# A change to a kernel

A Trainium2 kernel in raw Bass. Each change is traced through the code before it is run; then its result is given, and at the end why.

## The inputs

From the reference program:

~~~python
D_MODEL = 1024
BATCH = 1
SEQ = 512
DEPTH = 1
DEC_BATCH = 8
DEC_SEQ = 4
PAST_LEN = 4096
PAGE_SIZE = 128
H_A = 4
DV_A = D_MODEL // H_A
DK_A = DV_A // 2
CHUNK = 64
F_BIAS_LO = 3.0
F_BIAS_HI = 6.0
V_DIM = 128
H_B = D_MODEL // V_DIM
NOPE_DIM = 128
ROPE_DIM = 64
Q_LORA = 256
KV_LORA = 128
ROPE_THETA = 10000.0
Q_BLOCK = 128
SM_SCALE = (NOPE_DIM + ROPE_DIM) ** -0.5
D_FF = 2816
EPS = 1e-6
POOL_NUM = 5
POOL_DEN = 4
IN_SPLITS = (H_A * DK_A, H_A * DK_A, H_A * DV_A, H_A, H_A, H_A * DV_A, Q_LORA, KV_LORA, ROPE_DIM, D_MODEL, D_MODEL)
IN_COLS = 2 * H_A * DK_A + 2 * H_A * DV_A + 2 * H_A + Q_LORA + KV_LORA + ROPE_DIM + 2 * D_MODEL
kernel_name = "mlstm_mla_macaron_sandwich_step"
~~~

The reference program's inputs, by name, type and shape:

~~~text
x_prompt: float32 [1, 512, 1024]
x_sample: float32 [8, 4, 1024]
cache_kv_latent: float32 [1, 320, 128, 128]
cache_k_rope: float32 [1, 320, 128, 64]
state_mlstm_C: float32 [1, 8, 4, 256, 128]
state_mlstm_n: float32 [1, 8, 4, 128]
state_mlstm_m: float32 [1, 8, 4]
page_table: int32 [8, 32]
norm_ffn1_pre: float32 [1, 1024]
norm_ffn1_post: float32 [1, 1024]
w_ffn1_gu: float32 [1, 1024, 5632]
w_ffn1_down: float32 [1, 2816, 1024]
norm_mix_pre: float32 [1, 1024]
norm_mix_post: float32 [1, 1024]
w_in: float32 [1, 1024, 5576]
b_gates: float32 [1, 8]
w_uq: float32 [1, 256, 1536]
norm_q_lat: float32 [1, 256]
norm_kv_lat: float32 [1, 128]
w_uk: float32 [1, 128, 8, 128]
w_uv: float32 [1, 128, 8, 128]
norm_mlstm_h: float32 [1, 1024]
w_out: float32 [1, 1024, 1024]
norm_ffn2_pre: float32 [1, 1024]
norm_ffn2_post: float32 [1, 1024]
w_ffn2_gu: float32 [1, 1024, 5632]
w_ffn2_down: float32 [1, 2816, 1024]
~~~

## The kernel

This version passes the check below. Parts that the changes do not touch are left out, as marked.

~~~python
from contextlib import ExitStack
import concourse.bass as bass
from concourse import mybir
F32 = mybir.dt.float32
F32R = mybir.dt.float32r
I32 = mybir.dt.int32
ACT = mybir.ActivationFunctionType
ALU = mybir.AluOpType
AX = mybir.AxisListType
P = 128
D = 1024
KD = D // P
SEQ = 512
NB, TS = 8, 4
NS = NB * TS
T = SEQ + NS
HT = T // 2
FF = 2816
KF = FF // P
HA, DK, DV = 4, 128, 256
HB = 8
ROPE = 64
PAST, PAGE = 4096, 128
NPG = PAST // PAGE
NG = NB // 4
NCH = NPG // 4
EPS = 1e-6
SM = float(128 + ROPE) ** -0.5
DKS = float(DK) ** -0.5
NEG = -1e30
NT = SEQ // P
HT_T = HB * TS
SBUF_START, SBUF_END = 16512, 229344
UNIT = 11 * P
STAGE = {}
# ... lines 36 to 41 left out
ORDER = list(STAGE)
UNITS = _u
V_F1PRE, V_F1POST, V_MPRE, V_MPOST, V_F2PRE, V_F2POST, V_HN = (8 * i for i in range(7))
V_CQ, V_CKV, V_BI, V_BF = 56, 58, 59, 60
NV = 61
K_ID, K_PERM, K_MT, K_MQ, K_COS, K_SIN, K_BM, K_SMQ, K_SEL, K_SMT, K_OH = (
    0, 128, 256, 384, 512, 512 + T, 512 + 2 * T, 768 + 2 * T, 832 + 2 * T, 1344 + 2 * T, 1376 + 2 * T)
NK = K_OH + NB
class Ring:
    def __init__(self, banks):
        self.banks, self.n, self.at = banks, 0, {}
    def plan(self, names, trips=1):
        names = list(names)
        assert trips == 1 or len(names) % 2 == 0
        for k, name in enumerate(names):
            assert name not in self.at
            self.at[name] = (self.n + k, len(names))
        self.n += len(names) * trips
    def index(self, name, trip):
        first, per = self.at[name]
        return first + per * trip if isinstance(trip, int) else trip * per + first
    def bank(self, name):
        return self.banks[self.at[name][0] % 2]
    def earlier(self, name, trip=0):
        k = self.index(name, trip)
        return None if isinstance(k, int) and k < 2 else k - 1
    def filled(self, name, trip=0):
        return self.index(name, trip) + 1
    def taken(self, name, trip=0):
        return self.index(name, trip) + 1
def layer(nc, xT, w_gu1, w_dn1, w_in, w_out, w_gu2, w_dn2, w_pair, w_uv, vecs_d, consts_d, c0, m0_d, pages_d,
          lat_t, rope_t, lat, yT, ckv_out, kr_out, pC_out, pm_out, sC_out, sm_out):
    x_mid = nc.dram_tensor("x_mid", (P, KD, T), F32, kind="Internal").ap()
    weights = {"gu1": w_gu1, "dn1": w_dn1, "in": w_in, "out": w_out, "gu2": w_gu2, "dn2": w_dn2}
    with ExitStack() as ctx:
        def sem(name):
            return ctx.enter_context(nc.semaphore(name))
        cursor = [SBUF_START]
        def size(shape):
            n = 4
            for s in shape[1:]:
                n *= s
            return (n + 31) // 32 * 32
        def at(name, shape, where, dt=F32):
            assert where + size(shape) <= SBUF_END, (name, where + size(shape) - SBUF_END)
            return nc.alloc_sbuf_tensor_at(name, shape, dt, offset=where)
        def put(name, shape, dt=F32):
            t = at(name, shape, cursor[0], dt)
            cursor[0] += size(shape)
            return t
# ... lines 92 to 94 left out
        GT_AT = cursor[0]
        gt = put("gt", [P, 2, T])
        SG_AT = cursor[0]
# ... lines 98 to 108 left out
        X_AT = cursor[0]
        xhi = put("x_hi", [P, KD, T], F32R)
        XL_AT = cursor[0]
        xlo = put("x_lo", [P, KD, T], F32R)
        y_ffn = at("y_ffn", [P, KD, T], XL_AT)
        Z_AT = cursor[0]
# ... lines 115 to 117 left out
        cursor[0] = Z_AT
        qk = put("qk", [P, 2 * HA, T])
        V_AT = cursor[0]
# ... lines 121 to 125 left out
        krT = put("krT", [P, T])
        L_AT = cursor[0]
# ... lines 128 to 135 left out
        PT_AT = cursor[0]
# ... lines 137 to 150 left out
        cursor[0] = X_AT
        vtok = put("vtok", [P, NT + 1, HA, 257])
        ckvtok = put("ckvtok", [P, NT + 1, P])
        consts = put("consts", [P, NK])
        assert cursor[0] <= Z_AT, cursor[0] - Z_AT
        olat = at("olat", [P, HB, T], Z_AT)
        y_mix = at("y_mix", [P, KD, T], V_AT)
        kt = at("kt", [P, 4, SEQ], V_AT)
        vt = at("vt", [P, 4, SEQ], V_AT + 4 * 4 * SEQ)
        pr = at("pr", [P, NT, SEQ], V_AT)
        prT = at("prT", [P, 2, SEQ], V_AT + 4 * 4 * SEQ)
        cursor[0] = L_AT
        s_all = [put("s0", [P, PAST + NS]), at("s1", [P, PAST + NS], X_AT)]
        ktr = put("ktr", [ROPE, 4, SEQ])
        PAIR_END = cursor[0]
        qlat_s = put("qlat_s", [P, NB, HT_T])
        qrope_s = put("qrope_s", [ROPE, NB, HT_T])
        ptab = put("ptab", [1, NB * NPG], I32)
        sst = put("sst", [P, 32])
        pnn = put("pnn", [P, NS])
        ptnn = put("ptnn", [NS, P])
        wuv = put("wuv", [P, HB * P])
        cursor[0] = L_AT
# ... lines 174 to 177 left out
        qr = put("qr", [P, T])
# ... lines 179 to 183 left out
        acc = [ctx.enter_context(nc.psum_tensor(f"acc{i}", [P, 2, 512], F32)) for i in range(2)]
        A = Ring([ctx.enter_context(nc.psum_tensor(f"bank_a{i}", [P, 512], F32)) for i in range(2)])
        V = Ring([ctx.enter_context(nc.psum_tensor(f"bank_v{i}", [P, 512], F32)) for i in range(2)])
# ... lines 187 to 226 left out
        st_landed, st_out = [sem(f"st_landed{i}") for i in range(2)], [sem(f"st_out{i}") for i in range(2)]
        small_out = sem("small_out")
        mlstm_out = sem("mlstm_out")
        pair_landed, qr_ready, qs_done = sem("pair_landed"), sem("qr_ready"), sem("qs_done")
        mx_ready, ex_ready, inv_ready, pr_ready = sem("mx_ready"), sem("ex_ready"), sem("inv_ready"), sem("pr_ready")
        ptab_landed, wuv_landed = sem("ptab_landed"), sem("wuv_landed")
        kt_landed, vt_landed = [sem(f"kt_landed{j}") for j in range(4)], [sem(f"vt_landed{j}") for j in range(4)]
        kt_used, vt_used = sem("kt_used"), sem("vt_used")
        smx_ready, sex_ready, pn_ready, pnn_ready, so_read = (
            sem("smx_ready"), sem("sex_ready"), sem("pn_ready"), sem("pnn_ready"), sem("so_read"))
        mg_ready = sem("mg_ready")
        ident, perm = consts[:, K_ID:K_ID + P], consts[:, K_PERM:K_PERM + P]
        mask_st, mask_qk = consts[:, K_MT:K_MT + P], consts[:, K_MQ:K_MQ + P]
# ... lines 240 to 244 left out
        NORM = dict(f1pre=0, f1post=1, mpre=2, mpost=3, f2pre=4, f2post=5)
        def f32(ap):
            return ap.bitcast(F32)
        def halves(ap):
            return ap.rearrange("p (a t) -> p a t", a=2)
        def one(ap, i):
            return ap[bass.ds(i, 1)].rearrange("a p n -> (a p) n")
        def trips(eng, n, body):
            body(0)
            with eng.Fori(1, n - 1) as i:
                body(i)
            body(n - 1)
        def col(t, i, n=1):
            if isinstance(i, int):
                return t[:, i, :]
            return t[:, bass.ds(i, 1), :].rearrange("p a t -> p (a t)")
        block = ctx.enter_context(nc.Block())
        @block.sync
        def _(sp):
            sp.dma_start(x[:], xT).then_inc(in_landed, 16)
            sp.dma_start(vecs[:], vecs_d).then_inc(in_landed, 16)
            def weight_units(name, u, n):
                first, _, tiles, _, _ = STAGE[name]
                for j in range(n):
                    if not isinstance(u, int) or first + u + j >= 2:
                        sp.wait_ge(w_split, u + (first + j - 1))
                    src = weights[name][u + j] if isinstance(u, int) else one(weights[name], u + j)
                    sp.dma_start(raw[:, j % 2, 0:tiles * P], src).then_inc(w_landed[j % 2], 16)
            def weight_stage(name, start=0):
                n = STAGE[name][1]
                if start:
                    weight_units(name, start, 4 - start)
                elif name == "gu1":
                    weight_units(name, 0, 4)
                lo = 1 if start or name == "gu1" else 0
                with sp.Fori(lo, n // 4) as i:
                    weight_units(name, 4 * i, 4)
# ... lines 282 to 295 left out
            sp.wait_ge(lat_ready, 1)
            sp.dma_start(ckv_out, ckvT[:]).then_inc(small_out, 16)
            sp.dma_start(kr_out, krT[0:ROPE, :]).then_inc(small_out, 16)
            sp.wait_ge(row_sums, 1)
            sp.dma_start(pm_out, sml[0:4, 49:50]).then_inc(small_out, 16)
            sp.dma_start(sm_out, sml[0:4, 56:64]).then_inc(small_out, 16)
            for h in range(HA):
                sp.wait_ge(v_read, V.taken(f"u{h}{NB - 1}"))
                sp.dma_start(sC_out[h], st[:, h % 2, :]).then_inc(st_out[h % 2], 16)
                if h + 2 < HA:
                    sp.wait_ge(st_out[h % 2], 16 * (h // 2 + 1))
                    sp.dma_start(st[:, h % 2, :], c0[h + 2]).then_inc(st_landed[h % 2], 16)
            sp.dma_start(pC_out, pC[:]).then_inc(small_out, 16)
            sp.wait_ge(small_out, 16 * 5)
            for s in range(2):
                sp.wait_ge(st_out[s], 32)
            sp.wait_ge(mlstm_out, 1)
            sp.dma_start(ptab[:], pages_d).then_inc(ptab_landed, 16)
            sp.dma_start(wuv[:], w_uv).then_inc(wuv_landed, 16)
            sp.dma_start(wp[:], w_pair[0]).then_inc(pair_landed, 16)
            with sp.Fori(1, HB // 2) as hp:
                sp.wait_ge(a_ready, A.filled("ql11", hp + -1))
                sp.dma_start(wp[:], one(w_pair, hp)).then_inc(pair_landed, 16)
            sp.wait_ge(ptab_landed, 16)
            sp.wait_ge(v_read, V.taken("o1", HB // 2 - 1))
            sp.wait_ge(qs_done, HB)
            def keys(g, c):
                for j in range(4):
                    if not (g == 0 and isinstance(c, int)):
                        if j < 3:
                            sp.wait_ge(kt_used, c * 3 + (3 * NCH * g + j - 2))
                        else:
                            sp.wait_ge(a_ready, c + A.index(f"S{g}0", 0))
                    for q in range(4):
                        p = sp.value_load(ptab[0:1, bass.ds(c * 4 + ((4 * g + j) * NPG + q), 1)] if not isinstance(c, int)
                                          else ptab[0:1, (4 * g + j) * NPG + q:(4 * g + j) * NPG + q + 1],
                                          min_val=0, max_val=lat.shape[0] - 1)
                        sp.dma_start(kt[:, j, q * PAGE:(q + 1) * PAGE], one(lat_t, p)).then_inc(kt_landed[j], 16)
                        sp.dma_start(ktr[:, j, q * PAGE:(q + 1) * PAGE], one(rope_t, p)).then_inc(kt_landed[j], 16)
            def values(g, c):
                for j in range(4):
                    if not (g == 0 and isinstance(c, int)):
                        sp.wait_ge(vt_used, c * 4 + (4 * NCH * g + j - 3))
                    for q in range(4):
                        p = sp.value_load(ptab[0:1, bass.ds(c * 4 + ((4 * g + j) * NPG + q), 1)] if not isinstance(c, int)
                                          else ptab[0:1, (4 * g + j) * NPG + q:(4 * g + j) * NPG + q + 1],
                                          min_val=0, max_val=lat.shape[0] - 1)
                        sp.dma_start(vt[:, j, q * PAGE:(q + 1) * PAGE], one(lat, p)).then_inc(vt_landed[j], 16)
            for load in (keys, values):
                load(0, 0)
                with sp.Fori(1, NCH) as c:
                    load(0, c)
                with sp.Fori(0, NCH) as c:
                    load(1, c)
            weight_stage("out", 2)
            sp.wait_ge(x_split, 3 * KD)
            sp.dma_start(x[:], x_mid).then_inc(x_back, 16)
            weight_stage("gu2")
            weight_stage("dn2")
            sp.wait_ge(x_new, 3 * KD)
            sp.dma_start(yT, x[:]).then_inc(x_out, 16)
            sp.wait_ge(x_out, 16)
        @block.tensor
        def _(pe):
            def bank_a(name, trip=0):
                if A.earlier(name, trip) is not None:
                    pe.wait_ge(a_read, A.earlier(name, trip))
                return A.bank(name)
            def bank_v(name, trip=0):
                if V.earlier(name, trip) is not None:
                    pe.wait_ge(v_read, V.earlier(name, trip))
                return V.bank(name)
            def unit(U, slot, G, pair, hi, lo, tiles, first, last, ready=None, ready_at=0):
                pe.wait_ge(w_split, U + 1)
                if first and (not isinstance(G, int) or G >= 2):
# ... lines 371 to 381 left out
            def sum_squares(norm):
                pe.wait_ge(sq_added, KD * (NORM[norm] + 1))
                for a in range(2):
                    b = bank_a(f"{norm}{a}")
                    nc.tensor.matmul(b[:, 0:HT], ones[:], accq[:, a * HT:(a + 1) * HT],
                                     start=True, stop=True).then_inc(a_ready, 1)
            def dense(name, norm, x_at):
                u0, n, _, g0, _ = STAGE[name]
                def body(i):
                    for j in range(4):
                        start = isinstance(i, int) and i == 0 and j == 0
                        unit(4 * i + (u0 + j), j % 2, 4 * i + (g0 + j), j % 2, xhi, xlo, range(KD), True, True,
                             x_split if start else None, x_at)
                        if start and norm:
                            sum_squares(norm)
# ... lines 397 to 401 left out
            def down(name, h_at):
                u0, n, _, g0, _ = STAGE[name]
                def body(i):
                    for j in range(4):
                        start = isinstance(i, int) and i == 0 and j < 2
                        unit(4 * i + (u0 + j), j % 2, 2 * i + (g0 + j // 2), j // 2, hhi, hlo,
                             range(11 * (j % 2), 11 * (j % 2) + 11), j % 2 == 0, j % 2 == 1,
                             h_ready if start else None, h_at + 11 * (j % 2))
                trips(pe, n // 4, body)
            def blocks(b, srcs):
                at_col = 0
                for src in srcs:
                    r, c = src.shape
                    ins = nc.tensor.transpose(b[0:c, at_col:at_col + r], src, ident[0:r, 0:r])
                    at_col += r
                return ins
            def tiles_of(t):
                return [t[:, i * P:(i + 1) * P] for i in range(NT)]
# ... lines 420 to 425 left out
            for a in range(2):
                nc.tensor.matmul(bank_a(f"lat{a}")[:, 0:HT], ones[:], sq[:, 0, a * HT:(a + 1) * HT],
                                 start=True, stop=True).then_inc(a_ready, 1)
            pe.wait_ge(lat_sq, 3)
            for a in range(2):
                b = bank_a(f"latq{a}")
                nc.tensor.matmul(b[:, 0:HT], ones[:], sq[:, 1, a * HT:(a + 1) * HT], start=True, stop=False)
                nc.tensor.matmul(b[:, 0:HT], ones[:], sg[:, 0, a * HT:(a + 1) * HT],
                                 start=False, stop=True).then_inc(a_ready, 1)
            pe.wait_ge(c_landed, 32)
            for a in range(2):
                nc.tensor.matmul(bank_v(f"kr{a}")[0:ROPE, 0:HT], perm[0:ROPE, 0:ROPE],
                                 kraw[0:ROPE, a * HT:(a + 1) * HT], start=True, stop=True).then_inc(v_ready, 1)
            for v in range(2 * HA):
                blocks(bank_a(f"v{v}"), tiles_of(vT[:, v, :])).then_inc(a_ready, 1)
# ... lines 441 to 452 left out
            for h in range(HA):
                nc.tensor.matmul(bank_a(f"bm{h}")[:, 0:SEQ], sel[:, h, :], rows2[:, 0:SEQ],
                                 start=True, stop=True).then_inc(a_ready, 1)
                b = bank_a(f"bs{h}")
                nc.tensor.matmul(b[:, 0:NS], sel[:, h, :], rows2[:, SEQ:T], start=True, stop=True)
                nc.tensor.matmul(b[:, NS:72], sel[:, h, :], sml[0:4, 0:40], start=True, stop=True).then_inc(a_ready, 1)
                blocks(bank_a(f"kt{h}"), tiles_of(qk[:, HA + h, :])).then_inc(a_ready, 1)
                nc.tensor.transpose(bank_a(f"kts{h}")[0:NS, 0:P], qk[:, HA + h, SEQ:T], ident).then_inc(a_ready, 1)
                for j in range(NT):
                    nc.tensor.matmul(bank_v(f"s{h}{j}")[:, 0:SEQ - j * P], qk[:, HA + h, j * P:(j + 1) * P],
                                     qk[:, h, j * P:SEQ], start=True, stop=True).then_inc(v_ready, 1)
                nc.tensor.matmul(bank_v(f"ss{h}")[0:NS, 0:NS], qk[:, HA + h, SEQ:T], qk[:, h, SEQ:T],
                                 start=True, stop=True).then_inc(v_ready, 1)
                for i in range(NT):
                    pe.wait_ge(v_read, V.taken(f"s{h}{i}"))
# ... lines 468 to 480 left out
                ins.then_inc(v_ready, 1)
                pe.wait_ge(a_read, A.taken(f"kt{h}"))
                b = bank_v(f"pc{h}")
                for i in range(NT):
# ... lines 485 to 487 left out
                for r in range(NB):
                    nc.tensor.matmul(bank_v(f"u{h}{r}")[:, 0:257], akb[:, r, :], vtok[0:NS, NT, h, :],
                                     start=True, stop=True).then_inc(v_ready, 1)
                pe.wait_ge(hs_ready, h + 1)
                for a in range(2):
# ... lines 493 to 496 left out
            with pe.Fori(0, HB // 2) as hp:
# ... lines 498 to 505 left out
                for a in range(2):
                    pe.wait_ge(a_read, A.taken(f"q2{a}", hp))
                    nc.tensor.matmul(bank_v(f"rot{a}", hp)[:, 0:HT], perm, qrx[:, a * HT:(a + 1) * HT],
                                     start=True, stop=True).then_inc(v_ready, 1)
                for e in range(2):
                    for a in range(2):
                        b = bank_a(f"ql{e}{a}", hp)
                        nc.tensor.matmul(b[:, 0:HT], wp[:, 768 + e * P:768 + (e + 1) * P], qn[:, e, a * HT:(a + 1) * HT],
                                         start=True, stop=True).then_inc(a_ready, 1)
                pe.wait_ge(a_read, A.taken("ql11", hp))
                pe.wait_ge(qr_ready, hp * 2 + 2)
                for e in range(2):
                    for i in range(NT):
# ... lines 519 to 521 left out
                        nc.tensor.matmul(b[:, 0:(i + 1) * P], qr[ROPE * e:ROPE * (e + 1), i * P:(i + 1) * P],
                                         krT[ROPE * e:ROPE * (e + 1), 0:(i + 1) * P],
                                         start=False, stop=True).then_inc(a_ready, 1)
                    o = bank_v(f"o{e}", hp)
                    for i in range(NT):
# ... lines 527 to 533 left out
                    ins.then_inc(v_ready, 1)
            pe.wait_ge(qs_done, HB)
            for g in range(NG):
                with pe.Fori(0, NCH // 2) as i:
                    for s in range(2):
                        b = bank_a(f"S{g}{s}", i)
                        for j in range(4):
                            pe.wait_ge(kt_landed[j], i * 256 + 128 * (NCH * g + s + 1))
                            r = b[j * HT_T:(j + 1) * HT_T, :]
                            nc.tensor.matmul(r, qlat_s[:, 4 * g + j, :], kt[:, j, :], start=True, stop=False)
                            ins = nc.tensor.matmul(r, qrope_s[:, 4 * g + j, :], ktr[:, j, :], start=False, stop=True)
                            if j < 3:
                                ins.then_inc(kt_used, 1)
                        ins.then_inc(a_ready, 1)
                b = bank_a(f"new{g}")
                for j in range(4):
                    r = b[j * HT_T:(j + 1) * HT_T, 0:NS]
                    nc.tensor.matmul(r, qlat_s[:, 4 * g + j, :], ckvT[:, SEQ:T], start=True, stop=False)
                    ins = nc.tensor.matmul(r, qrope_s[:, 4 * g + j, :], krT[0:ROPE, SEQ:T], start=False, stop=True)
                ins.then_inc(a_ready, 1)
            for g in range(NG):
                o = [acc[j // 2][:, j % 2, 0:HT_T] for j in range(4)]
                pe.wait_ge(pnn_ready, g + 1)
                nc.tensor.transpose(bank_a(f"nt{g}")[0:NS, 0:P], pnn[:], ident).then_inc(a_ready, 1)
                pe.wait_ge(a_read, A.taken(f"nt{g}"))
# ... lines 559 to 565 left out
                def chunk_pair(i, last):
                    for s in range(2):
                        pe.wait_ge(pn_ready, i * 2 + (NCH * g + s + 1))
                        blocks(bank_a(f"p{g}{s}", i), tiles_of(pn[:, s, :])).then_inc(a_ready, 1)
                    for s in range(2):
                        pe.wait_ge(a_read, A.taken(f"p{g}{s}", i))
                        for j in range(4):
                            pe.wait_ge(vt_landed[j], i * 128 + 64 * (NCH * g + s + 1))
                            for q in range(4):
                                ins = nc.tensor.matmul(o[j], vt[:, j, q * P:(q + 1) * P],
                                                       ptn[:, s, q * P + j * HT_T:q * P + (j + 1) * HT_T],
                                                       start=False, stop=last and s == 1 and q == 3)
                            ins.then_inc(vt_used, 1)
                with pe.Fori(0, NCH // 2 - 1) as i:
                    chunk_pair(i, False)
                chunk_pair(NCH // 2 - 1, True)
            pe.wait_ge(wuv_landed, 16)
            pe.wait_ge(so_read, 4 * NG)
            for h in range(HB):
                for a in range(2):
                    nc.tensor.matmul(bank_v(f"y{h}{a}")[:, 0:HT], wuv[:, h * P:(h + 1) * P],
                                     olat[:, h, a * HT:(a + 1) * HT], start=True, stop=True).then_inc(v_ready, 1)
            dense("out", None, 2 * KD)
            sum_squares("mpost")
# ... lines 590 to 593 left out
        def _(act):
            own = [0]
            def link(ins):
                own[0] += 1
                ins.then_inc(achain, 1)
                act.wait_ge(achain, own[0])
            def hi_part(U, slot, tiles):
                act.wait_ge(w_landed[slot], (U // 2 if isinstance(U, int) else U[0]) * 16 + 16)
                if not isinstance(U, int) or U >= 2:
                    act.wait_ge(w_used, (U if isinstance(U, int) else U[1]) - 1)
                nc.scalar.activation(whi[:, slot, 0:tiles * P], raw[:, slot, 0:tiles * P], ACT.Copy)\
                    .then_inc(w_hi, 1)
            def next_unit(name, i, j, n):
                first, units, tiles, _, _ = STAGE[name]
                if isinstance(i, int) and 4 * i + j + 1 == units:
                    if name == ORDER[-1]:
                        return
                    tiles = STAGE[ORDER[ORDER.index(name) + 1]][2]
                U = first + j + 1
                if isinstance(i, int):
                    hi_part(4 * i + U, U % 2, tiles)
                else:
                    hi_part((i * 2 + U // 2, i * 4 + U), U % 2, tiles)
            def norm_in(norm, gain):
                n0 = KD * NORM[norm]
                for k in range(KD):
                    if norm != "f1pre":
                        act.wait_ge(x_new, KD * (1 if norm == "mpre" else 2) + k + 1 - KD)
                    nc.scalar.activation(xhi[:, k, :], x[:, k, :], ACT.Copy, scale=vecs[:, gain + k:gain + k + 1])\
                        .then_inc(xhi_done, 1)
                    if n0 + k >= 2:
                        act.wait_ge(sq_added, n0 + k - 1)
                    nc.scalar.activation(sq[:, k % 2, :], x[:, k, :], ACT.Square).then_inc(sq_written, 1)
            def rms(norm, out):
                for a in range(2):
                    act.wait_ge(a_ready, A.filled(f"{norm}{a}"))
                    nc.scalar.activation(out[:, a * HT:(a + 1) * HT], A.bank(f"{norm}{a}")[:, 0:HT], ACT.Sqrt,
                                         scale=1.0 / D, bias=eps[:]).then_inc(a_read, 1)
            def gate_up(name, norm, h_at):
                u0, n, _, g0, _ = STAGE[name]
                def body(i):
                    for j in range(4):
                        next_unit(name, i, j, n)
                        if isinstance(i, int) and i == 0 and j == 0:
                            rms(norm, rpre)
                        pair = i * 2 + (h_at + j // 2)
                        if j % 2 == 0:
                            act.wait_ge(acc_read, i * 4 + (g0 + j + 1))
                            nc.scalar.activation(sg[:, 0, :], gt[:, 0, :], ACT.Silu).then_inc(g_act, 1)
                        else:
                            act.wait_ge(h_full, pair + 1)
                            nc.scalar.activation(col(hhi, i * 2 + j // 2), sg[:, 1, :], ACT.Copy)\
                                .then_inc(h_hi_done, 1)
                trips(act, n // 4, body)
            def take_y(y, i, m, U, n):
                act.wait_ge(w_used, U + 1)
                src = acc[m % 2][:, :, 0:HT]
                nc.scalar.activation(halves(col(y, i)), src, ACT.Copy)
                act.wait_ge(sq_added, n - 1)
                nc.scalar.activation(halves(sq[:, m % 2, :]), src, ACT.Square).then_inc(acc_read, 1)
            def down(name, norm):
                u0, n, _, g0, _ = STAGE[name]
                def body(i):
                    for j in range(4):
                        next_unit(name, i, j, n)
                        if j % 2:
                            take_y(y_ffn, i * 2 + j // 2, j // 2, i * 4 + (u0 + j), i * 2 + (KD * NORM[norm] + j // 2))
                trips(act, n // 4, body)
                rms(norm, rt)
# ... lines 663 to 708 left out
            act.wait_ge(kr_half, 2)
            nc.scalar.activation(krT[ROPE:P, :], krT[0:ROPE, :], ACT.Copy).then_inc(kr_ready, 1)
            act.wait_ge(a_ready, A.filled("ct"))
            nc.scalar.activation(ckvtok[:, 0:NT, :], A.bank("ct")[:].rearrange("p (i n) -> p i n", i=NT), ACT.Copy)\
# ... lines 713 to 727 left out
            for h in range(HA):
# ... lines 729 to 733 left out
                nc.scalar.activation(smp[:], A.bank(f"bs{h}")[:, 0:72], ACT.Copy).then_inc(a_read, 1)
                act.wait_ge(a_ready, A.filled(f"kt{h}"))
                if h:
                    act.wait_ge(v_read, V.taken(f"pc{h - 1}"))
# ... lines 738 to 746 left out
                for j in range(NT + 1):
                    if h or j >= 2:
                        act.wait_ge(v_read, V.taken(f"s{h}{j - 2}") if j >= 2 else
                                    V.taken(f"s{h - 1}3" if j == 1 else f"ss{h - 1}"))
                    act.wait_ge(nmd_ready, 2 * h + (1 if j < NT else 2))
# ... lines 752 to 781 left out
                def take(e, i):
                    act.wait_ge(a_ready, A.filled(f"sc{e}{i}", hp))
                    nc.scalar.activation(pr[:, i, 0:(i + 1) * P], A.bank(f"sc{e}{i}")[:, 0:(i + 1) * P], ACT.Copy)\
                        .then_inc(a_read, 1)
                def expo(e, i):
                    act.wait_ge(mx_ready, hp * 8 + (4 * e + i + 1))
                    nc.scalar.activation(pr[:, i, 0:(i + 1) * P], pr[:, i, 0:(i + 1) * P], ACT.Exp, scale=SM,
                                         bias=sst[:, 4 + i:5 + i], accum_out=sst[:, 8 + i:9 + i]).then_inc(ex_ready, 1)
                def turned(e, i):
                    act.wait_ge(a_ready, A.filled(f"tr{e}{i}", hp))
                    nc.scalar.activation(prT[:, i % 2, 0:(i + 1) * P], A.bank(f"tr{e}{i}")[:, 0:(i + 1) * P], ACT.Copy)\
                        .then_inc(a_read, 1)
# ... lines 794 to 838 left out
        def _(dve):
            own = [0]
            def link(ins):
                own[0] += 1
                ins.then_inc(vchain, 1)
                dve.wait_ge(vchain, own[0])
            def loop_link(trip, per, k, ins):
                ins.then_inc(vchain, 1)
                dve.wait_ge(vchain, trip * per + (own[0] + k))
            def lo_part(U, slot, tiles):
                dve.wait_ge(w_hi, U + 1)
                nc.vector.tensor_tensor(wlo[:, slot, 0:tiles * P], raw[:, slot, 0:tiles * P],
                                        f32(whi[:, slot, 0:tiles * P]), ALU.subtract).then_inc(w_split, 1)
            def next_unit(name, i, j):
                first, units, tiles, _, _ = STAGE[name]
                if isinstance(i, int) and 4 * i + j + 1 == units:
                    if name == ORDER[-1]:
                        return
                    tiles = STAGE[ORDER[ORDER.index(name) + 1]][2]
                lo_part(i * 4 + (first + j + 1), (first + j + 1) % 2, tiles)
# ... lines 859 to 881 left out
            SQ = dict(f1pre=0, mpre=KD, f2pre=2 * KD)
            def inverse(out, src, name):
                dve.wait_ge(a_read, A.taken(f"{name}1"))
                link(nc.vector.reciprocal(out[:], src[:]))
            def gate_up(name, norm, h_at):
                u0, n, _, g0, _ = STAGE[name]
                def body(i):
                    for j in range(4):
                        next_unit(name, i, j)
                        if isinstance(i, int) and i == 0 and j == 0:
                            inverse(rpre, rpre, norm)
                        pair = i * 2 + (h_at + j // 2)
                        tile = i * 2 + j // 2
                        dve.wait_ge(w_used, i * 4 + (u0 + j + 1))
                        src, r = acc[j % 2][:, :, 0:HT], halves(rpre[:])
                        nc.vector.tensor_tensor(halves(gt[:, j % 2, :]), src, r, ALU.mult).then_inc(acc_read, 1)
                        if j % 2:
                            dve.wait_ge(g_act, pair + 1)
                            dve.wait_ge(acc_read, i * 4 + (g0 + j + 1))
                            if not isinstance(pair, int) or pair:
                                dve.wait_ge(h_ready, pair)
                            nc.vector.tensor_tensor(sg[:, 1, :], gt[:, 1, :], sg[:, 0, :], ALU.mult).then_inc(h_full, 1)
                            dve.wait_ge(h_hi_done, pair + 1)
                            nc.vector.tensor_tensor(col(hlo, tile), sg[:, 1, :], f32(col(hhi, tile)), ALU.subtract)\
                                .then_inc(h_ready, 1)
                trips(dve, n // 4, body)
            def sum_square(G, n, slot, first):
                dve.wait_ge(acc_read, G + 1)
                if first:
                    ins = nc.vector.tensor_copy(accq[:], sq[:, slot, :])
                else:
                    dve.wait_ge(sq_added, n)
                    ins = nc.vector.tensor_tensor(accq[:], accq[:], sq[:, slot, :], ALU.add)
                ins.then_inc(sq_added, 1)
            def down(name, norm):
                u0, n, _, g0, _ = STAGE[name]
                def body(i):
                    for j in range(4):
                        next_unit(name, i, j)
                        if j % 2:
                            sum_square(i * 2 + (g0 + j // 2), i * 2 + (KD * NORM[norm] + j // 2), j // 2,
                                       isinstance(i, int) and i == 0 and j == 1)
                trips(dve, n // 4, body)
                inverse(rpost, rt, norm)
# ... lines 926 to 936 left out
            def group(i, j, out):
                dve.wait_ge(w_used, i * 4 + (u0 + j + 1))
                nc.vector.tensor_tensor(halves(out), acc[j % 2][:, :, 0:HT], r, ALU.mult).then_inc(acc_read, 1)
# ... lines 940 to 972 left out
            Z, LOG, LF, B, M, MT = range(6)
# ... lines 974 to 985 left out
            for a in range(2):
# ... lines 987 to 991 left out
                dve.wait_ge(v_read, V.taken(f"kr{a}"))
                nc.vector.tensor_tensor(krT[0:ROPE, h_], krT[0:ROPE, h_], tmp[0:ROPE, h_], ALU.add).then_inc(kr_half, 1)
            dve.wait_ge(row_log, 1)
            dve.wait_ge(rows_clear, 1)
            link(nc.vector.scalar_tensor_tensor(out=lf, in0=z, scalar=0.0, in1=rowt[:, LOG, :], op0=ALU.min,
                                                op1=ALU.subtract))
            def by_req(ap):
                return ap.rearrange("p (b t) -> p b t", b=NB)
# ... lines 1000 to 1090 left out
                                                         op0=ALU.mult, op1=ALU.mult)
                ins.then_inc(v_read, 1)
            dve.wait_ge(v_read, V.taken(f"hs{HA - 1}"))
            dve.wait_ge(small_out, 16 * 5)
            for s in range(2):
                dve.wait_ge(st_out[s], 32)
            nc.vector.memset(sst[:], 0.0).then_inc(mlstm_out, 1)
            with dve.Fori(0, HB // 2) as hp:
                for a in range(2):
                    h_ = slice(a * HT, (a + 1) * HT)
                    dve.wait_ge(v_ready, V.filled(f"rot{a}", hp))
                    nc.vector.tensor_tensor(tmp[:, h_], V.bank(f"rot{a}")[:, 0:HT], sin[:, h_], ALU.mult)\
                        .then_inc(v_read, 1)
                    loop_link(hp, 18, a + 1, nc.vector.tensor_tensor(qr[:, h_], qrx[:, h_], cos[:, h_], ALU.mult))
                    dve.wait_ge(v_read, V.taken(f"rot{a}", hp))
                    nc.vector.tensor_tensor(qr[:, h_], qr[:, h_], tmp[:, h_], ALU.add).then_inc(qr_ready, 1)
                dve.wait_ge(a_read, A.taken("ql11", hp))
                dve.wait_ge(qr_ready, hp * 2 + 2)
                for e in range(2):
                    nc.vector.tensor_copy(qlat_s[:, :, bass.ds(hp * (2 * TS) + e * TS, TS)],
                                          ql[:, e, SEQ:T].rearrange("p (b t) -> p b t", b=NB))
                    nc.vector.tensor_copy(qrope_s[:, :, bass.ds(hp * (2 * TS) + e * TS, TS)],
                                          qr[ROPE * e:ROPE * (e + 1), SEQ:T].rearrange("p (b t) -> p b t", b=NB))\
                        .then_inc(qs_done, 1)
                def highest(e, i):
                    dve.wait_ge(a_read, A.taken(f"sc{e}{i}", hp))
                    d = pr[:, i, i * P:(i + 1) * P]
                    k = 3 + 8 * e
                    loop_link(hp, 18, k + 2 * i, nc.vector.tensor_tensor(d, d, mask_qk, ALU.add))
                    loop_link(hp, 18, k + 2 * i + 1, nc.vector.reduce_max(sst[:, i:i + 1], pr[:, i, 0:(i + 1) * P], AX.X))
                    nc.vector.tensor_scalar(sst[:, 4 + i:5 + i], sst[:, i:i + 1], -SM, None, ALU.mult).then_inc(mx_ready, 1)
# ... lines 1122 to 1142 left out
            for g in range(NG):
# ... lines 1144 to 1149 left out
                with dve.Fori(0, NCH // 2) as i:
                    for s in range(2):
                        dve.wait_ge(a_ready, A.index(f"p{g}{s}", i) - 1)
                        nc.vector.tensor_scalar(pn[:, s, :], s_all[g][:, bass.ds(i * (2 * SEQ) + s * SEQ, SEQ)], inv,
                                                None, ALU.mult).then_inc(pn_ready, 1)
                dve.wait_ge(vt_used, 4 * NCH * (g + 1))
                for j in range(4):
                    b = SEQ + TS * (4 * g + j)
# ... lines 1158 to 1206 left out
def constants():
    import numpy as np
    k = np.zeros((P, NK), np.float32)
    k[:, K_ID:K_ID + P] = np.eye(P)
    for i in range(P):
        k[i, K_PERM + (i // ROPE) * ROPE + (i + ROPE // 2) % ROPE] = 1
    s, t = np.arange(P)[:, None], np.arange(P)[None, :]
    k[:, K_MT:K_MT + P] = np.where(s <= t, 0, NEG)
    k[:, K_MQ:K_MQ + P] = np.where(t <= s, 0, NEG)
    half = ROPE // 2
    freq = (np.float32(10000.0) ** (-np.arange(half, dtype=np.float32) / np.float32(half))).astype(np.float32)
    pos = np.concatenate([np.arange(SEQ), PAST + np.tile(np.arange(TS), NB)]).astype(np.float32)
    ang = (freq[:, None] * pos[None, :]).astype(np.float32)
    k[:, K_COS:K_COS + T] = np.tile(np.cos(ang), (4, 1))
    k[:, K_SIN:K_SIN + T] = np.tile(np.concatenate([-np.sin(ang), np.sin(ang)]), (2, 1))
    own = np.repeat(np.eye(NB, dtype=np.float32), TS, axis=1)
    k[:, K_BM:K_BM + NB * NS] = own.reshape(-1)
    req, tok = np.arange(NS) // TS, np.arange(NS) % TS
    for g in range(NG):
        r, q = 4 * g + np.arange(P)[:, None] // HT_T, np.arange(P)[:, None] % TS
        k[:, K_SMQ + g * NS:K_SMQ + (g + 1) * NS] = np.where((req[None] == r) & (tok[None] <= q), 0, NEG)
    for h in range(HA):
        k[h, K_SEL + h * P:K_SEL + (h + 1) * P] = 1
    k[0:NS, K_SMT:K_SMT + NS] = np.where((req[:, None] == req[None]) & (tok[:, None] <= tok[None]), 0, NEG)
    k[0:NS, K_OH:K_OH + NB] = own.T
    return k
def kernel(**inputs):
# ... lines 1234 to 1237 left out
    def columns(w, n):
        return w.reshape(KD, P, n, P).transpose(2, 1, 0, 3).reshape(n, P, KD * P)
    def gate_up(w):
        w = w.reshape(D, 2, KF, P).transpose(0, 2, 1, 3).reshape(D, 2 * FF)
        return columns(w, 2 * KF)
    def down(w):
        return w.reshape(2, 11, P, KD, P).transpose(3, 0, 2, 1, 4).reshape(2 * KD, P, 11 * P)
    def rows_of(v, n):
        return v.reshape(n, P).T
# ... lines 1247 to 1259 left out
    for at, name, n in ((V_F1PRE, "norm_ffn1_pre", 8), (V_F1POST, "norm_ffn1_post", 8), (V_MPRE, "norm_mix_pre", 8),
                        (V_MPOST, "norm_mix_post", 8), (V_F2PRE, "norm_ffn2_pre", 8),
                        (V_F2POST, "norm_ffn2_post", 8), (V_HN, "norm_mlstm_h", 8), (V_CQ, "norm_q_lat", 2),
                        (V_CKV, "norm_kv_lat", 1)):
        vecs[:, at:at + n] = rows_of(a[name][0], n)
    vecs[0:HA, V_BI], vecs[0:HA, V_BF] = a["b_gates"][0, 0:HA], a["b_gates"][0, HA:]
    xs = np.concatenate([a["x_prompt"][0], a["x_sample"].reshape(NS, D)])
    c0 = np.concatenate([a["state_mlstm_C"][0].transpose(1, 3, 0, 2),
                         a["state_mlstm_n"][0].transpose(1, 2, 0)[..., None]], axis=3)
    feeds = [
        ("xT", xs.T.reshape(KD, P, T).transpose(1, 0, 2)),
        ("w_gu1", gate_up(a["w_ffn1_gu"][0])), ("w_dn1", down(a["w_ffn1_down"][0])), ("w_in", w_in),
        ("w_out", columns(a["w_out"][0], KD)),
        ("w_gu2", gate_up(a["w_ffn2_gu"][0])), ("w_dn2", down(a["w_ffn2_down"][0])),
        ("w_pair", w_pair), ("w_uv", a["w_uv"][0].reshape(P, HB * P)),
        ("vecs", vecs), ("consts", constants()),
        ("c0", c0.reshape(HA, P, NB * 257)), ("m0", a["state_mlstm_m"][0].T),
        ("pages", a["page_table"].reshape(1, -1).astype(np.int32)),
        ("lat_t", a["cache_kv_latent"][0].transpose(0, 2, 1)),
        ("rope_t", a["cache_k_rope"][0].transpose(0, 2, 1)), ("lat", a["cache_kv_latent"][0]),
    ]
    outs = [("yT", (P, KD, T)), ("ckv", (P, T)), ("kr", (ROPE, T)), ("pC", (P, HA, 257)), ("pm", (HA, 1)),
            ("sC", (HA, P, NB * 257)), ("sm", (HA, NB))]
    nc = bacc.Bacc("TRN2", target_bir_lowering=False, num_devices=1)
    arrays, args = {}, []
    for name, v in feeds:
        v = np.ascontiguousarray(v)
        arrays[f"in_{name}"] = v
        args.append(nc.dram_tensor(f"in_{name}", v.shape, mybir.dt.from_np(v.dtype), kind="ExternalInput").ap())
    for name, shape in outs:
        args.append(nc.dram_tensor(f"out_{name}", shape, F32, kind="ExternalOutput").ap())
# ... lines 1291 to 1301 left out
~~~

## The check

Each version is built for the chip and then run in the instruction-level simulator with its race detector on. The run must end, and the outputs must be finite and agree with the reference within bounds. A version can fail by a data race, a semaphore race, a deadlock, NaN or inf, wrong values, a read of memory that it has not written, or a refusal by the build. The simulator fills memory that was never written with NaN and refuses most reads of bytes that still belong to an earlier tile.

## Change 1, to the kernel above

~~~diff
--- before.py
+++ after.py
@@ -70,7 +70,7 @@
     def taken(self, name, trip=0):
         return self.index(name, trip) + 1
 def layer(nc, xT, w_gu1, w_dn1, w_in, w_out, w_gu2, w_dn2, w_pair, w_uv, vecs_d, consts_d, c0, m0_d, pages_d,
-          lat_t, rope_t, lat, yT, ckv_out, kr_out, pC_out, pm_out, sC_out, sm_out):
+          key_t, lat, yT, ckv_out, kr_out, pC_out, pm_out, sC_out, sm_out):
     x_mid = nc.dram_tensor("x_mid", (P, KD, T), F32, kind="Internal").ap()
     weights = {"gu1": w_gu1, "dn1": w_dn1, "in": w_in, "out": w_out, "gu2": w_gu2, "dn2": w_dn2}
     with ExitStack() as ctx:
@@ -155,16 +155,16 @@
         assert cursor[0] <= Z_AT, cursor[0] - Z_AT
         olat = at("olat", [P, HB, T], Z_AT)
         y_mix = at("y_mix", [P, KD, T], V_AT)
-        kt = at("kt", [P, 4, SEQ], V_AT)
-        vt = at("vt", [P, 4, SEQ], V_AT + 4 * 4 * SEQ)
+        vt = at("vt", [P, 8, SEQ], V_AT)
         pr = at("pr", [P, NT, SEQ], V_AT)
         prT = at("prT", [P, 2, SEQ], V_AT + 4 * 4 * SEQ)
         cursor[0] = L_AT
         s_all = [put("s0", [P, PAST + NS]), at("s1", [P, PAST + NS], X_AT)]
-        ktr = put("ktr", [ROPE, 4, SEQ])
+        cursor[0] = max(cursor[0], L_AT + size([P, 1024]) + 2 * size([P, 2, T]) + 2 * size([P, T]))
         PAIR_END = cursor[0]
+        kt = put("kt", [P, 4, 4, PAGE + ROPE])
         qlat_s = put("qlat_s", [P, NB, HT_T])
-        qrope_s = put("qrope_s", [ROPE, NB, HT_T])
+        qrope_s = put("qrope_s", [P, NB, HT_T])
         ptab = put("ptab", [1, NB * NPG], I32)
         sst = put("sst", [P, 32])
         pnn = put("pnn", [P, NS])
@@ -230,7 +230,7 @@
         pair_landed, qr_ready, qs_done = sem("pair_landed"), sem("qr_ready"), sem("qs_done")
         mx_ready, ex_ready, inv_ready, pr_ready = sem("mx_ready"), sem("ex_ready"), sem("inv_ready"), sem("pr_ready")
         ptab_landed, wuv_landed = sem("ptab_landed"), sem("wuv_landed")
-        kt_landed, vt_landed = [sem(f"kt_landed{j}") for j in range(4)], [sem(f"vt_landed{j}") for j in range(4)]
+        kt_landed, vt_landed = [sem(f"kt_landed{j}") for j in range(4)], [sem(f"vt_landed{j}") for j in range(8)]
         kt_used, vt_used = sem("kt_used"), sem("vt_used")
         smx_ready, sex_ready, pn_ready, pnn_ready, so_read = (
             sem("smx_ready"), sem("sex_ready"), sem("pn_ready"), sem("pnn_ready"), sem("so_read"))
@@ -319,6 +319,10 @@
             sp.wait_ge(ptab_landed, 16)
             sp.wait_ge(v_read, V.taken("o1", HB // 2 - 1))
             sp.wait_ge(qs_done, HB)
+            def page(g, j, n):
+                first = (4 * g + j) * NPG
+                entry = ptab[0:1, first + n:first + n + 1] if isinstance(n, int) else ptab[0:1, bass.ds(n + first, 1)]
+                return sp.value_load(entry, min_val=0, max_val=lat.shape[0] - 1)
             def keys(g, c):
                 for j in range(4):
                     if not (g == 0 and isinstance(c, int)):
@@ -327,25 +331,20 @@
                         else:
                             sp.wait_ge(a_ready, c + A.index(f"S{g}0", 0))
                     for q in range(4):
-                        p = sp.value_load(ptab[0:1, bass.ds(c * 4 + ((4 * g + j) * NPG + q), 1)] if not isinstance(c, int)
-                                          else ptab[0:1, (4 * g + j) * NPG + q:(4 * g + j) * NPG + q + 1],
-                                          min_val=0, max_val=lat.shape[0] - 1)
-                        sp.dma_start(kt[:, j, q * PAGE:(q + 1) * PAGE], one(lat_t, p)).then_inc(kt_landed[j], 16)
-                        sp.dma_start(ktr[:, j, q * PAGE:(q + 1) * PAGE], one(rope_t, p)).then_inc(kt_landed[j], 16)
-            def values(g, c):
-                for j in range(4):
-                    if not (g == 0 and isinstance(c, int)):
-                        sp.wait_ge(vt_used, c * 4 + (4 * NCH * g + j - 3))
-                    for q in range(4):
-                        p = sp.value_load(ptab[0:1, bass.ds(c * 4 + ((4 * g + j) * NPG + q), 1)] if not isinstance(c, int)
-                                          else ptab[0:1, (4 * g + j) * NPG + q:(4 * g + j) * NPG + q + 1],
-                                          min_val=0, max_val=lat.shape[0] - 1)
-                        sp.dma_start(vt[:, j, q * PAGE:(q + 1) * PAGE], one(lat, p)).then_inc(vt_landed[j], 16)
-            for load in (keys, values):
+                        sp.dma_start(kt[:, j, q, :], one(key_t, page(g, j, c * 4 + q))).then_inc(kt_landed[j], 16)
+            def values(g, i):
+                for s in range(2):
+                    for j in range(4):
+                        if not (g == 0 and isinstance(i, int)):
+                            sp.wait_ge(vt_used, i * 8 + (4 * NCH * g + 4 * s + j - 7))
+                        for q in range(4):
+                            sp.dma_start(vt[:, 4 * s + j, q * PAGE:(q + 1) * PAGE],
+                                         one(lat, page(g, j, i * 8 + (4 * s + q)))).then_inc(vt_landed[4 * s + j], 16)
+            for load, n in ((keys, NCH), (values, NCH // 2)):
                 load(0, 0)
-                with sp.Fori(1, NCH) as c:
+                with sp.Fori(1, n) as c:
                     load(0, c)
-                with sp.Fori(0, NCH) as c:
+                with sp.Fori(0, n) as c:
                     load(1, c)
             weight_stage("out", 2)
             sp.wait_ge(x_split, 3 * KD)
@@ -538,10 +537,13 @@
                     for s in range(2):
                         b = bank_a(f"S{g}{s}", i)
                         for j in range(4):
-                            pe.wait_ge(kt_landed[j], i * 256 + 128 * (NCH * g + s + 1))
-                            r = b[j * HT_T:(j + 1) * HT_T, :]
-                            nc.tensor.matmul(r, qlat_s[:, 4 * g + j, :], kt[:, j, :], start=True, stop=False)
-                            ins = nc.tensor.matmul(r, qrope_s[:, 4 * g + j, :], ktr[:, j, :], start=False, stop=True)
+                            pe.wait_ge(kt_landed[j], i * 128 + 64 * (NCH * g + s + 1))
+                            r = b[j * HT_T:(j + 1) * HT_T, :].rearrange("p (q t) -> p q t", q=4)
+                            nc.tensor.matmul(r, qlat_s[:, 4 * g + j, :], kt[:, j, :, 0:PAGE], start=True, stop=False)
+                            for u in range(2):
+                                at_p = slice(u * ROPE, (u + 1) * ROPE)
+                                ins = nc.tensor.matmul(r[:, :, u * ROPE:(u + 1) * ROPE], qrope_s[at_p, 4 * g + j, :],
+                                                       kt[at_p, j, :, PAGE:], start=False, stop=True)
                             if j < 3:
                                 ins.then_inc(kt_used, 1)
                         ins.then_inc(a_ready, 1)
@@ -549,7 +551,7 @@
                 for j in range(4):
                     r = b[j * HT_T:(j + 1) * HT_T, 0:NS]
                     nc.tensor.matmul(r, qlat_s[:, 4 * g + j, :], ckvT[:, SEQ:T], start=True, stop=False)
-                    ins = nc.tensor.matmul(r, qrope_s[:, 4 * g + j, :], krT[0:ROPE, SEQ:T], start=False, stop=True)
+                    ins = nc.tensor.matmul(r, qrope_s[0:ROPE, 4 * g + j, :], krT[0:ROPE, SEQ:T], start=False, stop=True)
                 ins.then_inc(a_ready, 1)
             for g in range(NG):
                 o = [acc[j // 2][:, j % 2, 0:HT_T] for j in range(4)]
@@ -570,9 +572,9 @@
                     for s in range(2):
                         pe.wait_ge(a_read, A.taken(f"p{g}{s}", i))
                         for j in range(4):
-                            pe.wait_ge(vt_landed[j], i * 128 + 64 * (NCH * g + s + 1))
+                            pe.wait_ge(vt_landed[4 * s + j], i * 64 + 64 * (NCH // 2 * g + 1))
                             for q in range(4):
-                                ins = nc.tensor.matmul(o[j], vt[:, j, q * P:(q + 1) * P],
+                                ins = nc.tensor.matmul(o[j], vt[:, 4 * s + j, q * P:(q + 1) * P],
                                                        ptn[:, s, q * P + j * HT_T:q * P + (j + 1) * HT_T],
                                                        start=False, stop=last and s == 1 and q == 3)
                             ins.then_inc(vt_used, 1)
@@ -1109,9 +1111,10 @@
                 for e in range(2):
                     nc.vector.tensor_copy(qlat_s[:, :, bass.ds(hp * (2 * TS) + e * TS, TS)],
                                           ql[:, e, SEQ:T].rearrange("p (b t) -> p b t", b=NB))
-                    nc.vector.tensor_copy(qrope_s[:, :, bass.ds(hp * (2 * TS) + e * TS, TS)],
-                                          qr[ROPE * e:ROPE * (e + 1), SEQ:T].rearrange("p (b t) -> p b t", b=NB))\
-                        .then_inc(qs_done, 1)
+                    for u in range(2):
+                        ins = nc.vector.tensor_copy(qrope_s[u * ROPE:(u + 1) * ROPE, :, bass.ds(hp * (2 * TS) + e * TS, TS)],
+                                                    qr[ROPE * e:ROPE * (e + 1), SEQ:T].rearrange("p (b t) -> p b t", b=NB))
+                    ins.then_inc(qs_done, 1)
                 def highest(e, i):
                     dve.wait_ge(a_read, A.taken(f"sc{e}{i}", hp))
                     d = pr[:, i, i * P:(i + 1) * P]
@@ -1266,6 +1269,8 @@
     xs = np.concatenate([a["x_prompt"][0], a["x_sample"].reshape(NS, D)])
     c0 = np.concatenate([a["state_mlstm_C"][0].transpose(1, 3, 0, 2),
                          a["state_mlstm_n"][0].transpose(1, 2, 0)[..., None]], axis=3)
+    rope_t = a["cache_k_rope"][0].reshape(-1, 2, ROPE, ROPE).transpose(0, 1, 3, 2).reshape(-1, P, ROPE)
+    key_t = np.concatenate([a["cache_kv_latent"][0].transpose(0, 2, 1), rope_t], axis=2)
     feeds = [
         ("xT", xs.T.reshape(KD, P, T).transpose(1, 0, 2)),
         ("w_gu1", gate_up(a["w_ffn1_gu"][0])), ("w_dn1", down(a["w_ffn1_down"][0])), ("w_in", w_in),
@@ -1275,8 +1280,7 @@
         ("vecs", vecs), ("consts", constants()),
         ("c0", c0.reshape(HA, P, NB * 257)), ("m0", a["state_mlstm_m"][0].T),
         ("pages", a["page_table"].reshape(1, -1).astype(np.int32)),
-        ("lat_t", a["cache_kv_latent"][0].transpose(0, 2, 1)),
-        ("rope_t", a["cache_k_rope"][0].transpose(0, 2, 1)), ("lat", a["cache_kv_latent"][0]),
+        ("key_t", key_t), ("lat", a["cache_kv_latent"][0]),
     ]
     outs = [("yT", (P, KD, T)), ("ckv", (P, T)), ("kr", (ROPE, T)), ("pC", (P, HA, 257)), ("pm", (HA, 1)),
             ("sC", (HA, P, NB * 257)), ("sm", (HA, NB))]
~~~

### Trace

1. Hunks in order.
- Signature and feeds: `lat_t`, `rope_t` become one `key_t` of shape [pages, 128, 192].
- Allocation: `vt` becomes [P, 8, SEQ] at `V_AT`; `ktr` is removed; the cursor gets a `max`; `kt` becomes `put` [P, 4, 4, 192] after `PAIR_END`; `qrope_s` grows to 128 partitions.
- `vt_landed`: 8 semaphores.
- SP: `page` helper; one DMA per key page; `values` loads two chunks per trip into 8 slots.
- PE scores: new `kt_landed` count; `r` becomes [32, 4, 128]; two rope matmuls, u = 0, 1.
- PE `new{g}`: `qrope_s[0:ROPE, ...]`.
- PE values: `vt_landed[4 * s + j]`, `vt[:, 4 * s + j, ...]`.
- DVE: two copies into `qrope_s`, `qs_done` on the last.
- Host: `rope_t` folded to [pages, 128, 64].

2. Layout. `reshape(-1, 2, ROPE, ROPE).transpose(0, 1, 3, 2)` gives partition u·64+d, column t, the rope dimension d of token u·64+t. The matmul for u contracts `qrope_s[at_p]` with `kt[at_p, j, :, PAGE:]` and writes columns q·128+u·64+t, the token's own score column. The moving operand has 4×64 = 256 columns and so has the output. DVE puts the same head's query into both halves of `qrope_s`. The arithmetic matches the old single rope matmul.

3. Space. Per partition `s0` takes 4128·4 = 16512 bytes. The `max` term is 4096 + 2·4352 + 2·2176 = 17152, so `PAIR_END` = L_AT + 17152. Old: 16512 + 8192 (`ktr`) = 24704 before `qlat_s`. New: 17152 + 12288 (`kt`) = 29440, a growth of 4736. `qrope_s` stays 1024 per partition. After `kt`: 1024 + 1024 + 1024 + 128 + 128 + 512 + 4096 = 7936, so the end is L_AT + 37376. `L_AT` depends on lines left out, so the total cannot be formed. `vt` covers V_AT to V_AT+16384, exactly the old `kt` plus old `vt`.

4. `kt_landed`. Each `keys` call adds 4·16 = 64 per j. Chunk c = 2i+s of group g needs 64·(8g+c+1). The wait `i * 128 + 64 * (NCH * g + s + 1)` gives 64 at g=0, i=0, s=0; 384 at g=0, i=2, s=1 (c=5); 1024 at g=1, i=3, s=1, the total of 16 loads. Can a later chunk's DMAs fill the count early? The next load of slot j waits on `kt_used` or `a_ready`, raised only after PE passed this wait. Exact.

5. `kt_used` now rides on the u=1 matmul. The Trainium skill, TensorE: Matmul & The Clock Gate, states that matmuls start and end in program order, so that increment covers the latent and u=0 reads of `kt`. The counts, 3 per chunk, are unchanged.

6. `vt` refill. PE adds one `vt_used` per (s, j), 8 per trip. Slot (s, j) at trip i of group g was last read by increment 32g + 8(i−1) + 4s + j + 1 = 8i + 32g + 4s + j − 7, the printed wait. Numbers: g=0, i=1, slot 0 waits 1; g=1, i=0, slot 0 waits 25, the first of g=0's trip 3; g=1, i=3, slot 7 waits 56. Landing: 64 per trip per slot; `i * 64 + 64 * (4g + 1)` gives 64, then 256 at g=0, i=3, and 512 at the end. Pages are `i * 8 + 4 * s + q`, up to 31 within NPG = 32. All consistent.

7. Does the first `values(0, 0)`, which has no wait, overwrite live bytes? It covers `pr` and `prT` at `V_AT`. SP has passed `sp.wait_ge(v_read, V.taken("o1", HB // 2 - 1))` before any load, the line that also guarded old `kt` over `pr`. `kt` no longer shares those bytes, so the score matmuls are not hit. `y_mix` is written after PE's last value matmul, which waited for every landing.

8. New home of `kt`. It begins at `PAIR_END`, past the 17152 bytes that match the `cursor[0] = L_AT` tensors around `qr`, whose list is partly left out. Its first DMA follows `small_out` ≥ 80, `st_out`, `mlstm_out`, the `o1` wait and `qs_done` ≥ 8. Every byte of `kt[:, j, q, :]` is written before the `kt_landed` wait lets PE read it.

9. DVE copies. One SBUF input each, 64 partitions, start 0 or 64 to start 0 or 64; the two outputs are disjoint partition halves. `qs_done` still rises twice per trip, 8 in all, on the last copy of each e, after `qlat_s` and u=0 on the same queue. `loop_link` counts are untouched.

10. The two rope matmuls against each other. The tile position follows the operands' start partition: u=0 reads partitions 0–63 (row tile 0), u=1 reads partitions 64–127 (row tile 64). Both write bank `S{g}{s}`, partitions 32j to 32j+31, one bank × quadrant, in different columns, back to back with no wait: `for u in range(2)` has no `wait_ge`, and u=0 carries no increment. The TensorE page says matmuls in distinct row groups run concurrently, starting within about 4 ns. The Trainium skill, PSUM — Partial Sum Buffer, says different row tiles cannot access the same bank at once, that software must synchronise them, and that two such writes of one tiling mode into one bank × quadrant raise the collision error at four or more fp32 columns. Each here writes 256 columns. Disjoint columns do not help, since the guard is by bank and quadrant.

11. Is this present in the old code? There the latent matmul uses all 128 rows and the rope matmul rows 0–63, so they share row group 0. The prompt path alternates `ROPE * e` rows but into separate banks `sc{e}{i}`, each after a full-row matmul. The pair with disjoint rows in one bank is new. It first executes at g=0, i=0, s=0, j=0, and again at every j.

12. Accumulation bits. `start=True` on the latent matmul clears the quadrant and sets all 512 columns; each rope matmul adds onto its own columns once. `stop=True` on u=0 has no effect on the bits per the PSUM page. No wrong sum arises from flags.

13. Weighing. Counts, layout and buffer reuse close in steps 2 and 4 to 9. Step 3 leaves a space refusal possible but not shown. Step 10 finds an unordered pair of TensorE writes from different row tiles into one PSUM bank and quadrant, present on every schedule at the first decode score chunk. The forecast is a PSUM bank conflict reported as a data race.

Verdict before the run: it fails with a data race (chance of passing: 30 in 100).

### Result

The version failed with a data race.

~~~text
PsumBankConflict: PSUM bank conflict (core 0): PE WRITE(bank_a0) and the earlier PE WRITE(bank_a0) both use PSUM bank 4, partitions 0-31, and nothing orders them: the earlier instruction is PE instruction #5858 and engine PE is only synchronized with PE instructions through #5856. PSUM collision: two Tensor Engine matmuls from different row tiles (stationary operands at SBUF partitions 0 and 64, tiling mode 64x32) write the same PSUM bank quadrant (partitions 0-31 and 0-31) without ordering. The PE array runs different row tiles of one tiling mode concurrently; on trn2 this is NRT error 1004 (PSUM_COLLISION) at 4 or more fp32 columns per matmul and silently wrong sums at 1-2 columns.
Prior Instruction I-5970 :  PE Matmult out=[dt.float32@bank_a0_set:[[512, 32], [128, 4], [1, 64]]] in=[dt.float32@kt_109_set+128:[[3072, 64], [192, 4], [1, 64]], dt.float32@qrope_s_111_set:[[256, 64], [1, 32]]] start_tensor_calc=False stop_tensor_calc=True tile_size=(64, 32) tile_position=(0, 0) 
Current Instruction I-5971 :  PE Matmult out=[dt.float32@bank_a0_set+64:[[512, 32], [128, 4], [1, 64]]] in=[dt.float32@kt_109_set+196736:[[3072, 64], [192, 4], [1, 64]], dt.float32@qrope_s_111_set+16384:[[256, 64], [1, 32]]] start_tensor_calc=False stop_tensor_calc=True tile_size=(64, 32) tile_position=(64, 0)  update:S[kt_used]++1
~~~

## Why change 1 failed

Another version passed the same check. Against the failing version (the hunks that bear on the fault; one other is left out):

~~~diff
--- before.py
+++ after.py
@@ -164,7 +164,7 @@
         PAIR_END = cursor[0]
         kt = put("kt", [P, 4, 4, PAGE + ROPE])
         qlat_s = put("qlat_s", [P, NB, HT_T])
-        qrope_s = put("qrope_s", [P, NB, HT_T])
+        qrope_s = put("qrope_s", [P, 2, NB, HT_T])
         ptab = put("ptab", [1, NB * NPG], I32)
         sst = put("sst", [P, 32])
         pnn = put("pnn", [P, NS])
@@ -541,9 +541,8 @@
                             r = b[j * HT_T:(j + 1) * HT_T, :].rearrange("p (q t) -> p q t", q=4)
                             nc.tensor.matmul(r, qlat_s[:, 4 * g + j, :], kt[:, j, :, 0:PAGE], start=True, stop=False)
                             for u in range(2):
-                                at_p = slice(u * ROPE, (u + 1) * ROPE)
-                                ins = nc.tensor.matmul(r[:, :, u * ROPE:(u + 1) * ROPE], qrope_s[at_p, 4 * g + j, :],
-                                                       kt[at_p, j, :, PAGE:], start=False, stop=True)
+                                ins = nc.tensor.matmul(r[:, :, u * ROPE:(u + 1) * ROPE], qrope_s[:, u, 4 * g + j, :],
+                                                       kt[:, j, :, PAGE:], start=False, stop=u == 1)
                             if j < 3:
                                 ins.then_inc(kt_used, 1)
                         ins.then_inc(a_ready, 1)
@@ -1096,6 +1095,8 @@
             dve.wait_ge(small_out, 16 * 5)
             for s in range(2):
                 dve.wait_ge(st_out[s], 32)
+            for u in range(2):
+                nc.vector.memset(qrope_s[(1 - u) * ROPE:(2 - u) * ROPE, u, :, :], 0.0)
             nc.vector.memset(sst[:], 0.0).then_inc(mlstm_out, 1)
             with dve.Fori(0, HB // 2) as hp:
                 for a in range(2):
@@ -1112,7 +1113,7 @@
                     nc.vector.tensor_copy(qlat_s[:, :, bass.ds(hp * (2 * TS) + e * TS, TS)],
                                           ql[:, e, SEQ:T].rearrange("p (b t) -> p b t", b=NB))
                     for u in range(2):
-                        ins = nc.vector.tensor_copy(qrope_s[u * ROPE:(u + 1) * ROPE, :, bass.ds(hp * (2 * TS) + e * TS, TS)],
+                        ins = nc.vector.tensor_copy(qrope_s[u * ROPE:(u + 1) * ROPE, u, :, bass.ds(hp * (2 * TS) + e * TS, TS)],
                                                     qr[ROPE * e:ROPE * (e + 1), SEQ:T].rearrange("p (b t) -> p b t", b=NB))
                     ins.then_inc(qs_done, 1)
                 def highest(e, i):
~~~

The fault is the loop `for u in range(2)` in the decode score matmuls. With `at_p`, u=0 takes `qrope_s` and `kt` from partitions 0–63 and u=1 from partitions 64–127, so I-5970 runs at `tile_position=(0, 0)` and I-5971 at `(64, 0)`, both of `tile_size=(64, 32)`. Both write `bank_a0`, partitions 0–31, 4×64 = 256 columns each. No wait stands between them, and only I-5971 increments `kt_used`.

The rule is in the message and in the Trainium skill, PSUM — Partial Sum Buffer, which agree: row tiles of one tiling mode run concurrently, and two of them writing one bank × quadrant raise error 1004 at four or more fp32 columns. A chip would be harmed too (not run). The earlier kernel had a single rope matmul per `j`, at rows 0–63, so no second row tile wrote that quadrant in the score loop.

The repair contracts over all 128 partitions: `qrope_s[:, u, 4 * g + j, :]` against `kt[:, j, :, PAGE:]`. Both matmuls then use the full row range, with no separate row tiles. The new `memset` zeroes the half of `qrope_s` at partitions other than u·64 to u·64+63, and the copy fills the matching half, so the other 64 tokens' keys contribute zero. This is a cure, not a silencing.

The trace in hindsight. Step 10 decided it, with the right pair, row tiles 0 and 64, quadrant 0–31 of `bank_a0` and 256 columns, all as the message prints. The "separate banks" of step 11 do not fit the code: ring `A` holds two banks, so the eight `sc{e}{i}` fills of a trip share them, and what orders a reuse is the `a_read` wait in `bank_a`.

The space doubt of step 3 is settled: the build accepted this version, and the passing one with a `qrope_s` of 2048 bytes per partition instead of 1024. No printed hunk of the passing version touches the counts of steps 4 and 6, so they most likely hold in the simulator.

Steps 7, 8 and 11 rested partly on left-out lines: the readers of `pr`, the tensors under `PAIR_END`, and the first matmul into `sc{e}{i}`. Step 11's old pair has both stationary operands starting at partition 0, so it is one row tile, and the message's rule needs different row tiles; the message also limits the rule to one tiling mode.

To carry over. When a change splits a contraction into matmuls whose operands start at different partitions (0 and 64), check whether they write the same PSUM bank and 32-partition quadrant with no wait between them. Disjoint output columns and program order on TensorE do not make that safe.
